# A change to a kernel

A Trainium2 kernel in raw Bass. Each change is traced through the code before it is run; then its result is given, and at the end why.

## The inputs

From the reference program:

~~~python
D_MODEL = 1024
BATCH = 1
SEQ = 128
DEPTH = 2
DEC_BATCH = 1
DEC_SEQ = 256
PAST_LEN = 128
GRID_W = 64
CHUNK = 128
Q_BLOCK = 128
EPS = 1e-6
H_SSD = 8
P_SSD = 64
D_SSD = H_SSD * P_SSD
G_SSD = 2
N_SSD = 64
CONV_W = 5
CONV_DIM = D_SSD + 2 * G_SSD * N_SSD
SSD_PROJ = D_SSD + CONV_DIM + 2 * H_SSD
H_RET = 4
DK_RET = 64
DV_RET = 64
D_RET = H_RET * DV_RET
RET_PROJ = 2 * H_RET * DK_RET + 2 * H_RET * DV_RET
H_MLA = 4
Q_RANK = 256
KV_RANK = 128
NOPE_DIM = 64
ROPE_DIM = 32
V_DIM = 64
D_MLA = H_MLA * V_DIM
MLA_PROJ = Q_RANK + KV_RANK + ROPE_DIM
ROPE_BASE = 10000.0
D_MIX = D_SSD + D_RET + D_MLA
D_IN = SSD_PROJ + RET_PROJ + MLA_PROJ
D_FF = -(-8 * D_MODEL // (3 * 256)) * 256
kernel_name = 'hybrid_ssd_retention_mla_diffusion_step'
~~~

The reference program's inputs, by name, type and shape:

~~~text
x_prompt: float32 [1, 128, 1024]
x_sample: float32 [1, 256, 1024]
c: float32 [1, 1024]
state_ssd: float32 [1, 2, 2, 8, 64, 64]
state_ret: float32 [1, 2, 2, 4, 64, 64]
cache_mla_ckv: float32 [1, 2, 128, 128]
cache_mla_krope: float32 [1, 2, 128, 32]
c_ctx: float32 [1024]
w_ada: float32 [2, 1024, 6144]
b_ada: float32 [2, 6144]
norm1_w: float32 [2, 1024]
w_in: float32 [2, 1024, 2736]
ssd_conv_w: float32 [2, 5, 768]
ssd_conv_b: float32 [2, 768]
ssd_dt_bias: float32 [2, 2, 8]
ssd_A_log: float32 [2, 2, 8]
ssd_D: float32 [2, 8]
ssd_norm_w: float32 [2, 512]
ret_decay_logit: float32 [2, 2, 4]
ret_gn_w: float32 [2, 256]
mla_q_norm_w: float32 [2, 256]
mla_w_uq: float32 [2, 256, 384]
mla_kv_norm_w: float32 [2, 128]
mla_w_ukv: float32 [2, 128, 512]
w_out: float32 [2, 1024, 1024]
norm2_w: float32 [2, 1024]
ffn_w1: float32 [2, 1024, 5632]
ffn_w2: float32 [2, 2816, 1024]
final_norm_w: float32 [1024]
~~~

## The kernel

This version passes the check below. Parts that the changes do not touch are left out, as marked.

~~~python
from contextlib import ExitStack
import numpy as np
import concourse.bass as bass
from concourse import mybir
F32 = mybir.dt.float32
F32R = mybir.dt.float32r
BF16 = mybir.dt.bfloat16
ALU = mybir.AluOpType
ACT = mybir.ActivationFunctionType
AX_X = mybir.AxisListType.X
P = 128
D = 1024
KD = D // P
DEPTH = 2
CTX, LAT = 128, 256
T = CTX + LAT
NCH = T // P
EPS = 1e-6
HS, HSG, NS = 8, 4, 64
HR, HM = 4, 4
RANKQ, RANKKV, ROPE, NOPE = 256, 128, 32, 64
DFF = 2816
KF = DFF // P
# ... lines 24 to 30 left out
BLK = KD * 2 * P
N_WIN, N_WOUT, N_F1, N_F2 = 11, 4, KF, 2 * KD
KW2 = KD // 2
F2BLK = KH2 * P
NB = N_WIN + N_WOUT + N_F1 + N_F2
TB = T + 2
FFN = N_WIN + N_WOUT
DOWN = FFN + N_F1
PART_TILES = 8
# ... lines 40 to 51 left out
(C_N2, C_CW, C_CB, C_SN, C_GN, C_QN, C_KN, C_DSK, C_DTB, C_ALOG, C_LGB, C_LGC, C_H0S, C_H0R, C_CKV, C_KR,
 C_UQ, C_UKV, SMALLW) = columns(KD, CONVW * 6, 6, 4, 2, 2, 1, 4, 16, 16, 8, 4, 512, 256, P, P, 768, 512)
(K_ID, K_ONE, K_EPS, K_BADA, K_FN, K_COND, K_N1, K_SUM, EARLY) = columns(P, P, 1, DEPTH * 48, KD, 2 * KD, DEPTH * KD, 2)
(K_U, K_L, K_SU, K_SL, K_BD, K_PF, K_PB, K_IP, K_IB, K_COS, K_SIN, K_PERM, K_PC, K_SEL, CONSTW) = \
    [EARLY + w for w in columns(*[P] * 9, LAT, LAT, NOPE + ROPE, 2, HS)]
# ... lines 57 to 63 stand in the diff
def program(nc, x_d, const_d, small_d, win_d, wdt_d, wout_d, wf1_d, wf2_d, wada0_d, wada_d, y_d, sssd_d, sret_d, ckv_d, kr_d):
    with ExitStack() as ctx:
        def sb(name, shape, dt=F32, stack=ctx):
            return stack.enter_context(nc.sbuf_tensor(name, shape, dt))
# ... lines 68 to 84 left out
        w_used = sem("w_used")
# ... lines 86 to 110 left out
        cc_ready = sem("cc_ready")
# ... lines 112 to 117 left out
        gsq_ready = sem("gsq_ready")
        ms_ready = sem("ms_ready")
        ln_ready = sem("ln_ready")
        y0_ready = sem("y0_ready")
        rstd_ready = sem("rstd_ready")
# ... lines 123 to 125 left out
        u_raw = sem("u_raw")
        u_ready = sem("u_ready")
# ... lines 128 to 148 left out
        qsc_ready = sem("qsc_ready")
# ... lines 150 to 153 left out
        ssd_y = sem("ssd_y")
        gates_ready = sem("gates_ready")
        ssd_gated = sem("ssd_gated")
# ... lines 157 to 159 left out
        kv_ready = sem("kv_ready")
        rvt_ready = sem("rvt_ready")
        rst_ps = sem("rst_ps")
        ret_state = sem("ret_state")
        rscore_ps = sem("rscore_ps")
        rprob_ready = sem("rprob_ready")
        qr_ready = sem("qr_ready")
        ry_ps = sem("ry_ps")
        ry_taken = sem("ry_taken")
        mu_ps = sem("mu_ps")
        centred = sem("centred")
        qn_ready = sem("qn_ready")
        ck_ready = sem("ck_ready")
        krot_ps = sem("krot_ps")
        kr_ready = sem("kr_ready")
        kh_rope = sem("kh_rope")
        q_ps = sem("q_ps")
        q_taken = sem("q_taken")
        rot_ps = sem("rot_ps")
        q_ready = sem("q_ready")
# ... lines 180 to 190 left out
        mix_src = sem("mix_src")
# ... lines 192 to 198 left out
        hid_lo_ready = sem("hid_lo_ready")
        y_ready = sem("y_ready")
        dve_step = sem("dve_step")
        stored = sem("stored")
        stage_in, ada_in = (stage_in0, stage_in1), (ada_in0, ada_in1, ada_in2, ada_in3)
        x = sb("x", [P, KD, T])
        h_hi, h_lo = sb("h_hi", [P, KD, TB], F32R), sb("h_lo", [P, KD, TB], F32R)
        shifted = sb("shifted", [P, 2, 2, 2])
        stage = sb("stage", [P, 2, BLK])
        whi, wlo = sb("whi", [P, 2, BLK], F32R), sb("wlo", [P, 2, BLK], F32R)
        dthi, dtlo = sb("dthi", [P, P], F32R), sb("dtlo", [P, P], F32R)
        adas = sb("adas", [P, 4, BLK // 2])
        small = sb("small", [P, SMALLW])
# ... lines 212 to 217 left out
        nv, ny, nt = (sb(n, [P, 2, T]) for n in ("nv", "ny", "nt"))
# ... lines 219 to 222 left out
        ps = ctx.enter_context(nc.psum_tensor("ps", [P, 8, 512], F32))
# ... lines 224 to 231 left out
        with ExitStack() as region:
# ... lines 233 to 243 left out
            late = sb("late", [P, 512], F32, region)[:]
# ... lines 245 to 250 left out
            with ExitStack() as part:
# ... lines 252 to 255 left out
                stm = sb("stm", [P, 2, 2, P], F32, part)
                with ExitStack() as edge:
                    ec = sb("ec", [P, 2, HSG, P], F32, edge)
                    cstack = sb("cstack", [P, 2, LAT], F32, edge)
                gsq = sb("gsq", [P, 4, T], F32, part)
# ... lines 261 to 266 stand in the diff
            kvt, qr = xt, (ew[:, :, 0:2, :], stm)
            rp = ew[:, :, 2:4, :]
            vtr = [stm[:, b].rearrange("p g i -> p (g i)") for b in range(2)]
            ry, ry2 = (xt[:].rearrange("p c n -> p (c n)")[:, b * 2 * T:(b + 1) * 2 * T]
                       .rearrange("p (m t) -> p m t", m=2) for b in range(2))
            with ExitStack() as part:
                kh = sb("kh", [P, HM, 512], F32, part)
                sb("attention_gap", [P, 6 * CONVT + NCH * 512 - HM * 512], F32, part)
# ... lines 275 to 281 stand in the diff
                mix_b2 = sb("mix_b2", [P, 2, T], F32R, part)
            mix_t = [(h_hi[:, k, 0:T], h_lo[:, k, 0:T]) for k in range(KW2)] + [
                (mix_b[:, k, :], mix_b[:, KW2 + k, :] if k < 2 else mix_b2[:, k - 2, :])
                for k in range(KW2)]
# ... lines 286 to 290 left out
        def cc(k, n=P):
            return const[:, k:k + n]
        def sc(k, n=1):
            return small[:, k:k + n]
# ... lines 295 to 298 left out
        ident, ones = cc(K_ID), cc(K_ONE)
        tri = (cc(K_U), cc(K_L))
        after = (cc(K_SL), cc(K_SU))
        eps = cc(K_EPS, 1)
        STATE_JOBS = ((0, 0), (0, 1), (1, 0), (2, 1))
# ... lines 304 to 310 left out
        def _(sp):
            def load_ada(p, k, w=1):
                for half in range(w):
                    b = k * w + half
                    sp.wait_ge(ada_used, p * KD + b + 1)
                    sp.dma_start(adas[:, b % 4, :], wada_d[(p - 2) * KD + b]).then_inc(ada_in[b % 4], 16)
            def load_w(L, n, src, width=BLK, i=0, per=0):
                j = slot(L, n)
                sp.wait_ge(w_split, i * per + (L * NB + n + 1))
                sp.dma_start(stage[:, j, 0:width], src).then_inc(stage_in[j], 16)
            def load_dt(L):
                if L:
                    sp.wait_ge(hid_lo_ready, L * KF)
                sp.dma_start(dt_stage, wdt_d[L]).then_inc(dt_in, 16)
            def load_win(L, n):
                load_w(L, n, win_d[L * N_WIN + n])
            sp.dma_start(const[:, 0:EARLY], const_d[:, 0:EARLY]).then_inc(const_in, 16)
            sp.dma_start(x[:, 0:KD // 2, :], x_d[:, 0:KD // 2, :]).then_inc(x_in0, 16)
            for L in range(DEPTH):
# ... lines 330 to 332 left out
                if L == 0:
                    sp.wait_ge(ada0_in[4], 16)
                    sp.dma_start(small[:], small_d[0]).then_inc(small_in, 16)
                    sp.wait_ge(ada0_in[6], 16)
                    sp.dma_start(const[:, EARLY:CONSTW], const_d[:, EARLY:CONSTW]).then_inc(rest_in, 16)
                for k in ADA_BESIDE[0]:
                    load_ada(L * 6 + 2, k)
                for n in range(2, N_WIN):
# ... lines 341 to 343 left out
                    if n == 7:
                        sp.wait_ge(ssd_state, L * 3 + 1)
                        sp.dma_start(sssd_d[L], sout[:].rearrange("p a b -> p (a b)")).then_inc(stored, 16)
# ... lines 347 to 350 left out
                sp.wait_ge(ret_state, L * 4 + 2)
                sp.dma_start(sret_d[L], rout[:]).then_inc(stored, 16)
                sp.wait_ge(ck_ready, L * 3 + 3)
                sp.dma_start(ckv_d[L], ck[:, 0:CTX]).then_inc(stored, 16)
                sp.dma_start(kr_d[L], u[KR0:KR0 + ROPE, U_KR, 0:CTX]).then_inc(stored, 16)
# ... lines 356 to 362 left out
                if L + 1 < DEPTH:
                    sp.wait_ge(fact2, L * 2 + 2)
                    sp.dma_start(small[:], small_d[L + 1]).then_inc(small_in, 16)
                with sp.Fori(1, L * 2 + (N_F1 // 2 - 4)) as i:
# ... lines 367 to 373 stand in the diff
                with sp.Fori(0, N_F2 // 2) as i:
                    for j in range(2):
                        load_w(L, DOWN + j, wf2_d[L * N_F2 + i * 2 + j], F2BLK, i, 2)
            for k in range(0, KD, 2):
                sp.wait_ge(y_ready, k + 2)
                sp.dma_start(y_d[:, k:k + 2, :], sq[:, k:k + 2, :]).then_inc(stored, 16)
            sp.wait_ge(stored, 16 * (4 * DEPTH + KD // 2))
        @block.tensor
        def _(pe):
            mm, tp = nc.tensor.matmul, nc.tensor.transpose
# ... lines 384 to 392 left out
            def w_ready(L, n, i=0, per=0):
                pe.wait_ge(w_split, i * per + (L * NB + n + 3))
            def wide_block(L, n, b, i=0, width=TB):
# ... lines 396 to 399 left out
                last.then_inc(w_used, 1)
            def ada_block(p, k, w=1):
                for half in range(w):
                    b = k * w + half
                    pe.wait_ge(ada_in[b % 4], p * 32 + 16 * (b // 4) - 48)
                    for j in range(4):
                        last = mm(ps[j * CW:(j + 1) * CW, 4, half * 256:half * 256 + 256], cond[:, k, :],
                                  adas[:, b % 4, j * 256:(j + 1) * 256], start=(b == 0), stop=(b == w * KD - 1))
                    last.then_inc(ada_used, 1)
# ... lines 409 to 413 left out
            def sum_squares(summed, total, squared, newest):
# ... lines 415 to 417 left out
                mm(ps[:, 7, 0:T], ones, newest, start=False, stop=True).then_inc(ms_ready, 1)
            pe.sem_inc(w_used, 2)
# ... lines 420 to 488 left out
            for L in range(DEPTH):
# ... lines 490 to 529 left out
                pe.wait_ge(u_raw if L else u_ready, 4)
# ... lines 531 to 550 left out
                for c in range(NCH):
                    for g in range(2):
# ... lines 553 to 561 left out
                        for hh in range(HSG):
                            h = g * HSG + hh
                            for d in range(2):
                                i0 = (2 * c + d) * P
                                last = mm(ps[:, 5 + d, hh * P:hh * P + P], sel[:, h:h + 1].to_broadcast([P, P]),
                                          cumt[:, i0:i0 + P], start=True, stop=True)
# ... lines 568 to 573 stand in the diff
                            pe.wait_ge(u_ready, L * N_WIN + 6)
                            for cr in range(NCH):
                                for t in range(4):
# ... lines 577 to 580 left out
                        if g == 0 and c:
                            pe.wait_ge(ssd_y, L * 3 + c)
# ... lines 583 to 585 left out
                        for pair in range(2):
                            heads = (2 * pair, 2 * pair + 1)
                            outs = [ps[o:o + 64, 4, (2 * g + pair) * P:(2 * g + pair) * P + P] for o in (0, 64)]
                            for hh, out in zip(heads, outs):
                                h = g * HSG + hh
                                last = mm(out, xt[:, c, h * 64:h * 64 + 64], ew[:, q % 2, hh, :], start=True, stop=(c == 0))
                            if c:
                                for hh, out in zip(heads, outs):
# ... lines 594 to 619 stand in the diff
                        rows = slice((r % 2) * 64, (r % 2) * 64 + 64)
# ... lines 621 to 631 stand in the diff
                    for m in range(2):
                        outs = [(2 * m + o, ps[o * 64:o * 64 + 64, m, c * P:c * P + P]) for o in range(2)]
                        for r, out in outs:
                            last = mm(out, kvt[:, c, 256 + r * 64:320 + r * 64], rp[:, r % 2, r // 2, :], start=True,
                                      stop=(c == 0))
                        if c:
                            for r, out in outs:
                                last = mm(out, enter_r[c - 1][:, r * 64:r * 64 + 64], qr[c - 1][:, r // 2, r % 2, :], start=False, stop=True)
# ... lines 640 to 681 stand in the diff
                    if kt >= 2:
# ... lines 683 to 694 stand in the diff
                        w_ready(L, n)
                    for k in range(KW2):
                        last = split_mm(ps[:, b, 0:T], wtile(slot(L, n), (m % 4) * KW2 + k), mix_t[half * KW2 + k], k, KW2)
                    last.then_inc(w_used if m % 4 == 3 else wo_ps, 1)
                def keys(c):
                    return (0, 1) if c == 0 else (CTX, 3)
                for i in range(NATT + 3):
                    if i == 2:
                        ada_turn(L * TURNS + 2, 2)
                    if i < NATT:
                        c, h = ATT[i]
                        k0, nk = keys(c)
# ... lines 707 to 719 left out
                    if 0 <= i - 3:
                        a = i - 3
                        c, h = ATT[a]
# ... lines 723 to 728 stand in the diff
                        last.then_inc(my_ps, 1)
                    if 0 <= i - 3 < KD:
                        m = i - 3
                        if m == 0:
                            pe.wait_ge(mix_ready, L * KD + KW2)
# ... lines 734 to 737 left out
                def wout_part(m, k0, k1):
# ... lines 739 to 741 left out
                    if k1 == KW2:
                        last.then_inc(w_used if m % 4 == 3 else wo_ps, 1)
# ... lines 744 to 766 left out
                last.then_inc(w_used, 1)
# ... lines 768 to 804 left out
        def _(act):
# ... lines 806 to 815 left out
            def rstd(val, src, width, inv):
                act.wait_ge(ms_ready, val)
                act.wait_ge(rstd_ready, val)
                y = ny[:, 0:width, :]
                f(y, src, ACT.Ln, bias=eps, scale=inv).then_inc(ln_ready, 1)
                act.wait_ge(ln_ready, val)
                f(y, y, ACT.Exp, scale=-0.5).then_inc(y0_ready, 1)
# ... lines 823 to 863 left out
            for L in range(DEPTH):
# ... lines 865 to 894 left out
                def first_taps(t):
                    act.wait_ge(u_ready, L * N_WIN + t // 2 + 1)
                    for a in (t, t + 1):
                        f(v[:, a, :], upad[:, a, 0:CONVT], ACT.Copy, scale=sc(C_CW + a)).then_inc(tap_ready, 1)
# ... lines 899 to 907 left out
                f(expa[:], sc(C_ALOG, 16), ACT.Exp).then_inc(exps_ready, 1)
                act.wait_ge(abs_ready, L + 1)
                f(sps[:], spp[:], ACT.Exp, scale=-1.0).then_inc(exps_ready, 1)
# ... lines 911 to 918 left out
                f(cum[:].rearrange("p d c h -> p (d c h)"), ps[:, 5, 0:48], ACT.Copy).then_inc(cum_ready, 1)
                f(tedt[:].rearrange("p d c h -> p (d c h)"), ps[:, 5, 48:96], ACT.Exp).then_inc(cum_ready, 1)
                f(cd[:], ps[:, 5, 96:96 + HS], ACT.Exp).then_inc(cum_ready, 1)
                act.wait_ge(cumt_ps, L + 1)
                f(cumt[:], cum_rows, ACT.Copy).then_inc(cumt_hi, 1)
# ... lines 924 to 928 left out
                for c in range(NCH):
                    act.wait_ge(tr_ps, L * 4 + c + 1)
                    f(xt[:, c, :], ps[:, (6, 7, 0)[c], :], ACT.Copy).then_inc(tr_ready, 1)
# ... lines 932 to 935 left out
                for g in range(2):
                    rows = slice(g * 64, g * 64 + 64)
                    for half in range(2):
                        f(cstack[half * 64:half * 64 + 64, g, :], v[rows, 5, CS[1]:CS[1] + LAT], ACT.Copy).then_inc(cc_ready, 1)
                act.wait_ge(tr_ps, L * 4 + 4)
                f(bt[:].rearrange("p c n -> p (c n)"), ps[:, 5, P:P + T], ACT.Copy).then_inc(tr_ready, 1)
                for c in range(NCH):
                    for g in range(2):
                        q = 2 * c + g
                        if c:
                            act.wait_ge(row_ps, L * 6 + q + 1)
                            act.wait_ge(y_ps, L * 6 + q)
                            for d in range(2):
                                half = slice(d * 64, d * 64 + 64)
                                f(ec[half, g].rearrange("p h i -> p (h i)"), ps[half, 5 + d, :], ACT.Exp).then_inc(ec_ready, 1)
                        split_next(4 + q)
# ... lines 952 to 959 stand in the diff
                            win_out(10)
                            act.wait_ge(y_ps, L * 6 + 6)
                            act.wait_ge(kv_ps, L * 3 + NCH)
                            f(kvt[:, NCH - 1, :], ps[:, 5 + NCH - 1, :], ACT.Copy).then_inc(kv_ready, 1)
                        if q == 0:
                            act.wait_ge(rest_in, 16)
                            for d in range(2):
                                for r in range(HR):
                                    f(rmt[d][:, r % 2, r // 2, :], cc((K_PF, K_PB)[d]), ACT.Exp,
                                      scale=lg[:, d * HR + r:d * HR + r + 1])
                                for m in range(2):
                                    f(rq[d][:, m, :], cc((K_IP, K_IB)[d]), ACT.Exp,
                                      scale=lg[:, 8 + 2 * m + d:9 + 2 * m + d])
                                f(ter[:, d, :], lg[:, d * HR:d * HR + HR], ACT.Exp, scale=cc(K_PC + d, 1))
                            for d, half in enumerate(halves):
                                last = f(cdr[half], lg[half, d * HR:d * HR + HR], ACT.Exp, scale=float(P))
                            last.then_inc(rexp_ready, 1)
                act.wait_ge(u_ready, L * N_WIN + N_WIN)
# ... lines 978 to 1012 stand in the diff
                        act.wait_ge(max_ready, L * NATT + i + 1)
                        if i >= 2:
                            act.wait_ge(pt_ps, L * NATT + i - 1)
                        f(pr[:, i % 2, 0:nk * P], ps[:, i % 2, 0:nk * P], ACT.Exp, bias=att[:, 1, i:i + 1], scale=SCALE,
                          accum_out=att[:, 2, i:i + 1]).then_inc(p_exp, 1)
                    if i >= 2:
# ... lines 1019 to 1023 left out
                        f(pt[:, a % 2, 0:nk * P], ps[:, 2 + a % 2, 0:nk * P], ACT.Copy).then_inc(pt_ready, 1)
# ... lines 1025 to 1037 left out
                for k in range(KD):
                    act.wait_ge(x_ready, L * 24 + k + 2 + KD)
                    scaled_high(k, 32)
                    square(k)
# ... lines 1042 to 1048 stand in the diff
                        ffn_tile(L, i, j, BLK)
                for j in range(2):
                    ffn_tile(L, N_F1 // 2 - 1, j, F2BLK)
                def down_square(t):
# ... lines 1053 to 1057 left out
                    f(nv[:, t % 2, :], x[:, t, :], ACT.Square).then_inc(sq_ready, 1)
                use_exp_and_ln()
                if L + 1 < DEPTH:
                    act.wait_ge(fact1, 2)
                    act.wait_ge(w_used, L * NB + DOWN + 2)
# ... lines 1063 to 1074 left out
        def _(dve):
            steps = [0]
            tt, ts, stt = nc.vector.tensor_tensor, nc.vector.tensor_scalar, nc.vector.scalar_tensor_tensor
            def step(ins):
                steps[0] += 1
                ins.then_inc(dve_step, 1)
                dve.wait_ge(dve_step, steps[0])
            def split_lo(L, n, width=BLK, i=0, per=0):
                g = L * NB + n
                dve.wait_ge(w_hi, i * per + (g + 1))
                tt(wlo[:, g % 2, 0:width], stage[:, g % 2, 0:width], whi[:, g % 2, 0:width].bitcast(F32), ALU.subtract)\
                    .then_inc(w_split, 1)
            def split_dt(L):
                dve.wait_ge(dt_hi, L + 1)
                tt(dtlo[:], dt_stage, dthi[:].bitcast(F32), ALU.subtract).then_inc(dt_split, 1)
# ... lines 1090 to 1092 left out
            def ada_mod(turn, p, w=1, bank=4):
                dve.wait_ge(ada_tr, turn + 1)
                for half in range(w):
                    for st in range(2):
                        t0 = (p + half) * PART_TILES
# ... lines 1098 to 1102 left out
            def rstd(val, src, width, inv):
                n, y, t = nv[:, 0:width, :], ny[:, 0:width, :], nt[:, 0:width, :]
                dve.wait_ge(ln_ready, val)
                ts(n, src, -0.5 * inv, -0.5 * EPS, ALU.mult, ALU.add)
                dve.wait_ge(y0_ready, val)
                step(tt(t, y, y, ALU.mult))
                step(tt(t, t, n, ALU.mult))
                stt(n, t, 1.5, y, ALU.add, ALU.mult).then_inc(rstd_ready, 1)
                dve.wait_ge(rstd_ready, val + 1)
# ... lines 1112 to 1122 left out
            def mix_low(L, k, src):
                dve.wait_ge(mix_hi, L * KD + k + 1)
                tt(mix_t[k][1], src, mix_t[k][0].bitcast(F32), ALU.subtract).then_inc(mix_ready, 1)
# ... lines 1126 to 1137 left out
            def mixer_gates(L):
                dve.wait_ge(mod_ready, L * TURNS + 3)
                nc.vector.tensor_copy(modl[:, 16:24, :], mod[:, base(L, 16), :]).then_inc(gate1_ready, 1)
                dve.wait_ge(gate1_ready, L + 1)
# ... lines 1142 to 1196 left out
            for L in range(DEPTH):
# ... lines 1198 to 1307 left out
                for c in range(NCH):
                    for g in range(2):
# ... lines 1310 to 1340 left out
                        if q == 1:
# ... lines 1342 to 1346 left out
                            tt(rm, rmt[0], rmt[1], ALU.add).then_inc(rmat_ready, 1)
                            ts(ter[:], ter[:], 0.125, None, ALU.mult).then_inc(rmat_ready, 1)
# ... lines 1349 to 1357 left out
                def ret_end(s):
                    c, d = STATE_JOBS[s]
                    dve.wait_ge(rst_ps, L * 4 + s + 1)
# ... lines 1361 to 1363 left out
                    else:
                        last = tt(enter_r[1 - d][half], enter_r[1 - d][half], ps[half, 5 + s % 2, 0:256], ALU.add)
                    last.then_inc(ret_state, 1)
                def ret_probs(c):
                    dve.wait_ge(rscore_ps, L * 3 + c + 1)
                    if c:
# ... lines 1370 to 1377 stand in the diff
                    z = u[:, U_Z:U_Z + 4, t0:t1]
                    tt(z, z, v[:, 0:4, c0:c0 + t1 - t0], ALU.mult).then_inc(ssd_gated, 1)
                ret_end(2)
# ... lines 1381 to 1420 stand in the diff
                        dve.wait_ge(q_ready, L * 2 + hp)
                    q = qh[rrow, 2 * hp:2 * hp + 2, CTX:T]
# ... lines 1423 to 1428 stand in the diff
                        m = i - 1
                        dve.wait_ge(gates_ready, L * 2 + 2)
                        step(stt(ry[:, m, :], ry[:, m, :], sc(C_GN + m), nv[:, m, :], ALU.mult, ALU.mult))
                        tt(ry[:, m, :], ry[:, m, :], u[:, U_G + m, :], ALU.mult).then_inc(mix_src, 1)
# ... lines 1433 to 1436 left out
                    if i < NATT:
# ... lines 1438 to 1440 left out
                        ts(att[:, 1, i:i + 1], att[:, 0, i:i + 1], -SCALE, None, ALU.mult).then_inc(max_ready, 1)
                    if i >= 1:
# ... lines 1443 to 1447 left out
                        ts(w, w, att[:, 3, a:a + 1], None, ALU.mult).then_inc(p_ready, 1)
# ... lines 1449 to 1459 left out
                for m in range(KD):
# ... lines 1461 to 1464 left out
                        scaled_low(L * 16 + KD + m, m - 1, 32)
                    if m == 5:
# ... lines 1467 to 1473 stand in the diff
                    shifted_from(j, 2 * j)
                    tt(t[:], ps[:, 2 * j:2 * j + 2, 0:T], over(nv[:, 0, :], 2), ALU.mult).then_inc(up_raw, 1)
                    split_lo(L, FFN + j + 2, width, i, 2)
                    dve.wait_ge(silu_ready, L * N_F1 + i * 2 + (j + 1))
                    for st, t0, t1 in streams:
# ... lines 1479 to 1496 left out
                if L + 1 < DEPTH:
                    dve.wait_ge(mod_ready, (L + 1) * TURNS + 2)
                    nc.vector.tensor_copy(modl[:, 0:8, :], mod[:, base(L + 1, 0), :]).then_inc(fact1, 1)
                    stt(modl[:, 8:16, :], mod[:, base(L + 1, 8), :], 1.0, spread(cc(K_N1 + (L + 1) * KD, KD), 2, [P, KD]),
                        ALU.add, ALU.mult).then_inc(fact1, 1)
                for j in range(2):
                    ffn_tile(N_F1 // 2 - 1, j, F2BLK)
                for t in range(KD):
# ... lines 1505 to 1510 left out
                    dve.wait_ge(w_used, L * NB + DOWN + 2 * t + 1 + 3)
# ... lines 1512 to 1518 left out
            for k in range(KD):
                stt(sq[:, k, :], x[:, k, :], cc(K_FN + k, 1), nv[:, 0, :], ALU.mult, ALU.mult).then_inc(y_ready, 1)
        @block.gpsimd
        def _(pool):
            g = nc.gpsimd
            dtv = dts[:, 0:48].rearrange("p (c d h) -> p c d h", c=NCH, d=2)
            for L in range(DEPTH):
                pool.wait_ge(abs_ready, L + 1)
                g.tensor_copy(late, small[:, C_H0S:C_H0S + 512]).then_inc(h0_copied, 1)
# ... lines 1528 to 1620 left out
def kernel(x_prompt, x_sample, c, state_ssd, state_ret, cache_mla_ckv, cache_mla_krope, c_ctx, w_ada, b_ada, norm1_w,
# ... lines 1622 to 1628 left out
    def tiles(a):
# ... lines 1630 to 1661 left out
    small = cat([
# ... lines 1663 to 1668 left out
        arr(mla_w_ukv).reshape(n, P, HM, 2, 64).transpose(0, 1, 3, 2, 4).reshape(n, P, 512)], axis=2)
# ... lines 1670 to 1691 left out
~~~

## The check

Each version is built for the chip and then run in the instruction-level simulator with its race detector on. The run must end, and the outputs must be finite and agree with the reference within bounds. A version can fail by a data race, a semaphore race, a deadlock, NaN or inf, wrong values, a read of memory that it has not written, or a refusal by the build. The simulator fills memory that was never written with NaN and refuses most reads of bytes that still belong to an earlier tile.

## Change 1, to the kernel above

~~~diff
--- before.py
+++ after.py
@@ -57,7 +57,7 @@
 U_RQ, U_RK, U_RV, U_MQ, U_CKV, U_KR, U_Z, U_G = 0, 2, 4, 6, 8, 9, 10, 14
 KR0 = NOPE
 CUMR = (0, 64, 96)
-RSTD = 6
+RSTD = 5
 SUMS = KD - 2
 ATT = [(c, h) for c in range(NCH) for h in range(HM)]
 NATT = len(ATT)
@@ -261,6 +261,7 @@
                 cumt = sb("cumt", [P, 2 * T], BF16, part)
                 vte = [a[:, d].rearrange("p h i -> p (h i)") for a in (ew, amat) for d in range(2)]
             lat = slice(LATC + 2, LATC + 2 + LAT)
+            rt = late.rearrange("p (a t) -> p a t", a=2)
             rmt = [upad[:, 2 * d:2 * d + 2, lat].rearrange("p o (m i) -> p o m i", m=2) for d in range(2)]
             rm = upad[:, 4:6, lat].rearrange("p o (m i) -> p o m i", m=2)
             rq = [upad[:, 2 * d:2 * d + 2, 2:2 + CTX] for d in range(2)]
@@ -275,7 +276,7 @@
                 ck = sb("ck", [P, 512], F32, part)
                 kr = sb("kr", [P, 512], F32, part)
                 vm = sb("vm", [P, 4, 256], F32, part)
-                rt = sb("rt", [P, 2, LAT], F32, part)
+                sb("rotation_gap", [P, 2, LAT], F32, part)
                 qh = sb("qh", [P, HM, T], F32, part)
             with ExitStack() as part:
                 sb("mix_gap", [P, 6 * CONVT + 2 * T], F32, part)
@@ -367,7 +368,7 @@
                     load_up(i)
                 for t in range(3 - 2 * L):
                     load_up(t + L * 2 + N_F1 // 2 - 4)
-                    sp.wait_ge(rstd_ready, L * RSTD + 7)
+                    sp.wait_ge(rstd_ready, L * RSTD + 6)
                     for k in range(KD):
                         load_ada(t + L * 6 + 5, k)
                 load_up(N_F1 // 2 - 1)
@@ -568,6 +569,11 @@
                         last.then_inc(row_ps, 1)
                         win_block(L, 5 + q)
                         if q == 5:
+                            pe.wait_ge(gsq_ready, L * 4 + 2)
+                            pe.wait_ge(u_raw if L else u_ready, 10)
+                            for m in range(3):
+                                last = mm(ps[:, m // 2, 0:T], ones, gsq[:, m, :], start=(m != 1), stop=(m != 0))
+                            last.then_inc(ms_ready, 1)
                             pe.wait_ge(seg_ready, L * 6 + 6)
                             pe.wait_ge(ec_ready, L * 8 + 8)
                             pe.wait_ge(stm_ready, L * 12 + 12)
@@ -594,26 +600,18 @@
                                     s0 = (g * HSG + hh) * 64
                                     last = mm(out, enter[c - 1][:, s0:s0 + 64], ec[:, g, hh, :], start=False, stop=True)
                         last.then_inc(y_ps, 1)
-                def mean_square(n, tiles):
-                    pe.wait_ge(gsq_ready, L * 4 + n)
-                    for m, src in enumerate(tiles):
-                        last = mm(ps[:, 7, 0:T], ones, src, start=(m == 0), stop=(m == len(tiles) - 1))
-                    last.then_inc(ms_ready, 1)
-                for s, (c, d) in enumerate(STATE_JOBS):
-                    pe.wait_ge(kv_ready, L * 3 + max(c + 1, min(s + 1, 2)))
-                    pe.wait_ge(rvt_ready, L * 4 + s + 1)
-                    if s >= 2:
-                        pe.wait_ge(ret_state, L * 4 + s - 1)
-                    for r in range(HR):
-                        last = mm(ps[d * 64:d * 64 + 64, 5 + s % 2, r * 64:r * 64 + 64],
-                                  kvt[:, c, r * 64:r * 64 + 64], vtr[s % 2][:, r * 64:r * 64 + 64], start=True, stop=True)
-                    last.then_inc(rst_ps, 1)
-                pe.wait_ge(ssd_y, L * 3 + 3)
-                ada_block(L * 6 + 3, 0, 2)
-                ada_block(L * 6 + 3, 1, 2)
-                pe.wait_ge(ret_state, L * 4 + 4)
-                pe.wait_ge(u_ready, L * N_WIN + N_WIN)
-                for c in range(NCH):
+                def ret_states(jobs):
+                    for s in jobs:
+                        c, d = STATE_JOBS[s]
+                        pe.wait_ge(kv_ready, L * 3 + max(c + 1, min(s + 1, 2)))
+                        pe.wait_ge(rvt_ready, L * 4 + s + 1)
+                        if s >= 2:
+                            pe.wait_ge(ret_state, L * 4 + s - 1)
+                        for r in range(HR):
+                            last = mm(ps[d * 64:d * 64 + 64, 5 + s % 2, r * 64:r * 64 + 64],
+                                      kvt[:, c, r * 64:r * 64 + 64], vtr[s % 2][:, r * 64:r * 64 + 64], start=True, stop=True)
+                        last.then_inc(rst_ps, 1)
+                def ret_scores(c):
                     if c:
                         pe.wait_ge(rprob_ready, L * 3 + c)
                     for r in range(HR):
@@ -621,11 +619,7 @@
                         last = mm(ps[:, 2 + r % 2, (r // 2) * P:(r // 2) * P + P], u[rows, U_RK + r // 2, c * P:c * P + P],
                                   u[rows, U_RQ + r // 2, c * P:c * P + P], start=True, stop=True)
                     last.then_inc(rscore_ps, 1)
-                    if c:
-                        pe.wait_ge(rstd_ready, L * RSTD + 2 + c)
-                    mean_square(c + 1, ([gsq[:, m, :] for m in range(4)], [gsq[:, m, :] for m in range(2)],
-                                        [gsq[:, 2, :]])[c])
-                    ada_block(L * 6 + 3, 2 + c, 2)
+                def ret_values(c):
                     pe.wait_ge(rprob_ready, L * 3 + c + 1)
                     if c:
                         pe.wait_ge(qr_ready, L * 8 + 4 * c)
@@ -640,42 +634,53 @@
                     last.then_inc(ry_ps, 1)
                 hrow = slice(0, NOPE + ROPE)
                 perm = const[hrow, K_PERM:K_PERM + NOPE + ROPE]
-                mm(ps[hrow, 5, 0:LAT], perm, u[hrow, U_KR, CTX:T], start=True, stop=True).then_inc(krot_ps, 1)
-                pe.wait_ge(ry_taken, L + 1)
-                for m in range(2):
-                    last = mm(ps[:, m, 0:T], cc(K_BD), ry[:, m, :], start=True, stop=True)
-                last.then_inc(mu_ps, 1)
-                ada_block(L * 6 + 3, 5, 2)
+                ret_states((0, 1))
+                pe.wait_ge(ssd_y, L * 3 + 3)
+                ada_block(L * 6 + 3, 0, 2)
+                ada_block(L * 6 + 3, 1, 2)
                 pe.wait_ge(qn_ready, L * 2 + 2)
-                pe.wait_ge(rprob_ready, L * 3 + 3)
                 for h in range(HM):
-                    if h == 2:
-                        pe.wait_ge(centred, L + 1)
-                        pe.wait_ge(gsq_ready, L * 4 + 4)
-                        for m in range(2):
-                            last = mm(ps[:, m, 0:T], cc(K_BD), ry2[:, m, :], start=True, stop=True)
-                        last.then_inc(ms_ready, 1)
                     if h >= 2:
                         pe.wait_ge(q_taken, L * HM + h - 1)
                     for k in range(2):
                         c0 = C_UQ + k * 384 + h * 96
-                        last = mm(ps[0:96, 2 + h % 2, 0:T], small[:, c0:c0 + 96], u[:, U_MQ + k, :],
+                        last = mm(ps[0:96, h % 2, 0:T], small[:, c0:c0 + 96], u[:, U_MQ + k, :],
                                   start=(k == 0), stop=(k == 1))
                     last.then_inc(q_ps, 1)
-                ada_block(L * 6 + 3, 6, 2)
-                pe.wait_ge(kr_ready, L * 3 + 3)
+                ret_states((2, 3))
+                pe.wait_ge(u_ready, L * N_WIN + N_WIN)
+                ret_scores(0)
+                mm(ps[hrow, 7, 0:LAT], perm, u[hrow, U_KR, CTX:T], start=True, stop=True).then_inc(krot_ps, 1)
+                ada_block(L * 6 + 3, 2, 2)
+                pe.wait_ge(ret_state, L * 4 + 4)
                 pe.wait_ge(q_taken, L * HM + HM)
                 for h in range(HM):
                     last = mm(ps[hrow, 5 + h // 2, (h % 2) * LAT:(h % 2) * LAT + LAT], perm, qh[hrow, h, CTX:T],
                               start=True, stop=True)
                     if h % 2:
                         last.then_inc(rot_ps, 1)
+                ret_values(0)
+                ret_scores(1)
+                pe.wait_ge(gsq_ready, L * 4 + 3)
+                pe.wait_ge(kr_ready, L * 3 + 3)
+                for m in range(4):
+                    last = mm(ps[:, 7, 0:T], ones, gsq[:, m, :], start=(m == 0), stop=(m == 3))
+                last.then_inc(ms_ready, 1)
+                ret_values(1)
+                ret_scores(2)
+                ada_block(L * 6 + 3, 3, 2)
+                ret_values(2)
+                ada_block(L * 6 + 3, 4, 2)
                 pe.wait_ge(ck_ready, L * 3 + 3)
                 for hp in range(2):
                     c0 = C_UKV + hp * 128
                     mm(ps[:, 2 + hp, 0:512], small[:, c0:c0 + 128], ck[:, 0:512], start=True, stop=True).then_inc(k_ps, 1)
+                pe.wait_ge(ry_taken, L + 1)
+                for m in range(2):
+                    last = mm(ps[:, m, 0:T], cc(K_BD), ry[:, m, :], start=True, stop=True)
+                last.then_inc(mu_ps, 1)
                 wv = small[:, C_UKV + 256:C_UKV + 512]
-                pe.wait_ge(rstd_ready, L * RSTD + 5)
+                pe.wait_ge(rstd_ready, L * RSTD + 4)
                 for kt in range(4):
                     if kt == 1:
                         pe.wait_ge(k_ready, L * HM + 2)
@@ -683,12 +688,18 @@
                         pe.wait_ge(vm_ready, L * 4 + kt - 1)
                     mm(ps[:, 2 if kt % 2 else 7, 0:256], ck[:, kt * P:kt * P + P], wv, start=True, stop=True)\
                         .then_inc(vm_ps, 1)
+                ada_block(L * 6 + 3, 5, 2)
+                pe.wait_ge(q_ready, L * 2 + 2)
+                pe.wait_ge(centred, L + 1)
+                pe.wait_ge(gsq_ready, L * 4 + 4)
+                for m in range(2):
+                    last = mm(ps[:, 5 + m, 0:T], cc(K_BD), ry2[:, m, :], start=True, stop=True)
+                last.then_inc(ms_ready, 1)
+                ada_block(L * 6 + 3, 6, 2)
                 ada_block(L * 6 + 3, 7, 2)
-                pe.wait_ge(q_ready, L * 2 + 2)
                 pe.wait_ge(kh_rope, L + 1)
                 pe.wait_ge(k_ready, L * HM + HM)
                 pe.wait_ge(vm_ready, L * 4 + 4)
-                pe.wait_ge(rstd_ready, L * RSTD + 6)
                 def wout_tile(half, m, b):
                     n = N_WIN + 2 * half + m // 4
                     if m % 4 == 0:
@@ -723,6 +734,8 @@
                         k0, nk = keys(c)
                         pe.wait_ge(pt_ready, L * NATT + a + 1)
                         o = (h % 2) * 64
+                        if a == 0:
+                            pe.wait_ge(rstd_ready, L * RSTD + 5)
                         for kt in range(nk):
                             last = mm(ps[o:o + 64, 5 + h // 2, c * P:c * P + P], vm[:, k0 // P + kt, h * 64:h * 64 + 64],
                                       pt[:, a % 2, kt * P:kt * P + P], start=(kt == 0), stop=(kt == nk - 1))
@@ -952,8 +965,17 @@
                         act.wait_ge(seg_ready, L * 6 + q + 1)
                         w = ew[:, q % 2].rearrange("p h i -> p (h i)")
                         f(w, w, ACT.Exp).then_inc(e_ready, 1)
+                        if q == 5:
+                            f(gsq[:, 0:2, :], u[:, U_MQ:U_MQ + 2, :], ACT.Square).then_inc(gsq_ready, 1)
+                            f(gsq[:, 2, :], u[:, U_CKV, :], ACT.Square).then_inc(gsq_ready, 1)
                         win_out(4 + q)
                         if q == 5:
+                            act.wait_ge(ms_ready, L * RSTD + 2)
+                            act.wait_ge(rstd_ready, L * RSTD + 2)
+                            f(ny[:, 0, :], ps[:, 0, 0:T], ACT.Ln, bias=eps, scale=1.0 / RANKQ)
+                            f(ny[:, 1, :], ps[:, 1, 0:T], ACT.Ln, bias=eps, scale=1.0 / RANKKV).then_inc(ln_ready, 1)
+                            act.wait_ge(ln_ready, L * RSTD + 2)
+                            f(ny[:], ny[:], ACT.Exp, scale=-0.5).then_inc(y0_ready, 1)
                             for cr in range(NCH - 1):
                                 act.wait_ge(kv_ps, L * 3 + cr + 1)
                                 f(kvt[:, cr, :], ps[:, 5 + cr, :], ACT.Copy).then_inc(kv_ready, 1)
@@ -978,35 +1000,29 @@
                 f(u[:, U_Z:U_Z + 4, :], u[:, U_Z:U_Z + 4, :], ACT.Silu).then_inc(gates_ready, 1)
                 f(u[:, U_G:U_G + 2, :], u[:, U_G:U_G + 2, :], ACT.Silu).then_inc(gates_ready, 1)
                 use_exp_and_ln()
-                act.wait_ge(ssd_gated, L * 2 + 2)
-                f(gsq[:], u[:, U_Z:U_Z + 4, :], ACT.Square).then_inc(gsq_ready, 1)
                 rrow = slice(KR0, KR0 + ROPE)
                 f(ck[:, P:2 * P], sc(C_CKV, P), ACT.Copy).then_inc(ck_ready, 1)
                 f(kr[rrow, 0:CTX], u[rrow, U_KR, 0:CTX], ACT.Copy).then_inc(kr_ready, 1)
                 f(kr[rrow, CTX:2 * P], small[rrow, C_KR:C_KR + P], ACT.Copy).then_inc(kr_ready, 1)
+                for h in range(HM):
+                    act.wait_ge(q_ps, L * HM + h + 1)
+                    f(qh[0:96, h, :], ps[0:96, h % 2, 0:T], ACT.Copy).then_inc(q_taken, 1)
+                act.wait_ge(ssd_gated, L * 2 + 2)
+                f(gsq[:], u[:, U_Z:U_Z + 4, :], ACT.Square).then_inc(gsq_ready, 1)
                 split_hi(L, N_WIN + 1)
-                rstd(L * RSTD + 2, ps[:, 7:8, 0:T], 1, 1.0 / (HS * 64))
-                f(gsq[:, 0:2, :], u[:, U_MQ:U_MQ + 2, :], ACT.Square).then_inc(gsq_ready, 1)
-                f(gsq[:, 2, :], u[:, U_CKV, :], ACT.Square).then_inc(gsq_ready, 1)
+                rstd(L * RSTD + 3, ps[:, 7:8, 0:T], 1, 1.0 / (HS * 64))
                 act.wait_ge(w_used, L * NB + N_WIN + 2)
                 for k in range(4):
                     mix_high(L, k, u[:, U_Z + k, :])
-                rstd(L * RSTD + 3, ps[:, 7:8, 0:T], 1, 1.0 / RANKQ)
-                rstd(L * RSTD + 4, ps[:, 7:8, 0:T], 1, 1.0 / RANKKV)
-                for h in range(HM):
-                    act.wait_ge(q_ps, L * HM + h + 1)
-                    f(qh[0:96, h, :], ps[0:96, 2 + h % 2, 0:T], ACT.Copy).then_inc(q_taken, 1)
-                    if h == 0:
-                        act.wait_ge(centred, L + 1)
-                        f(ry2[:], ry[:], ACT.Square).then_inc(gsq_ready, 1)
-                    if h == 1:
-                        rstd(L * RSTD + 5, ps[:, 0:2, 0:T], 2, 1.0)
                 for h in range(HM):
                     act.wait_ge(k_ps, L * 2 + h // 2 + 1)
                     f(kh[0:64, h, :], ps[h % 2 * 64:h % 2 * 64 + 64, 2 + h // 2, 0:512], ACT.Copy).then_inc(k_ready, 1)
                 for kt in range(4):
                     act.wait_ge(vm_ps, L * 4 + kt + 1)
                     f(vm[:, kt, :], ps[:, 2 if kt % 2 else 7, 0:256], ACT.Copy).then_inc(vm_ready, 1)
+                act.wait_ge(centred, L + 1)
+                f(ry2[:], ry[:], ACT.Square).then_inc(gsq_ready, 1)
+                rstd(L * RSTD + 4, ps[:, 5:7, 0:T], 2, 1.0)
                 for i in range(NATT + 2):
                     if i < NATT:
                         nk = 1 if ATT[i][0] == 0 else 3
@@ -1042,7 +1058,7 @@
                     if k == 4:
                         split_hi(L, FFN)
                 split_hi(L, FFN + 1)
-                rstd(L * RSTD + 6, ps[:, 7:8, 0:T], 1, 1.0 / D)
+                rstd(L * RSTD + 5, ps[:, 7:8, 0:T], 1, 1.0 / D)
                 nc.scalar.preload_act_table(ACT.Silu)
                 with act.Fori(0, N_F1 // 2 - 1) as i:
                     for j in range(2):
@@ -1370,8 +1386,23 @@
                         dve.wait_ge(ry_ps, L * 3 + c)
                     tt(rp[:], ps[:, 2:4, 0:256].rearrange("p o (m i) -> p o m i", m=2), rm, ALU.mult)\
                         .then_inc(rprob_ready, 1)
+                n, y, t = nv[:], ny[:], nt[:]
+                dve.wait_ge(ln_ready, L * RSTD + 2)
+                for m, rank in enumerate((RANKQ, RANKKV)):
+                    ts(nv[:, m, :], ps[:, m, 0:T], -0.5 / rank, -0.5 * EPS, ALU.mult, ALU.add)
+                dve.wait_ge(y0_ready, L * RSTD + 2)
+                step(tt(t, y, y, ALU.mult))
+                step(tt(t, t, n, ALU.mult))
+                stt(n, t, 1.5, y, ALU.add, ALU.mult).then_inc(rstd_ready, 1)
+                dve.wait_ge(rstd_ready, L * RSTD + 3)
+                for m in range(2):
+                    q = u[:, U_MQ + m, :]
+                    stt(q, q, sc(C_QN + m), nv[:, 0, :], ALU.mult, ALU.mult).then_inc(qn_ready, 1)
                 ret_end(0)
                 ret_end(1)
+                for k0, t0, t1 in ((0, 0, CTX), (2 * P, CTX, T)):
+                    stt(ck[:, k0:k0 + t1 - t0], u[:, U_CKV, t0:t1], sc(C_KN), nv[:, 1, t0:t1], ALU.mult, ALU.mult)\
+                        .then_inc(ck_ready, 1)
                 dve.wait_ge(ssd_y, L * 3 + 3)
                 dve.wait_ge(gates_ready, L * 2 + 1)
                 for c0, t0, t1 in ((0, 0, CTX), (LATC, CTX, T)):
@@ -1381,40 +1412,15 @@
                 ret_end(3)
                 dve.wait_ge(rmat_ready, L * 2 + 2)
                 ret_probs(0)
-                split_lo(L, N_WIN + 1)
-                rstd(L * RSTD + 2, ps[:, 7:8, 0:T], 1, 1.0 / (HS * 64))
-                for m in range(4):
-                    z = u[:, U_Z + m, :]
-                    stt(z, z, sc(C_SN + m), nv[:, 0, :], ALU.mult, ALU.mult).then_inc(mix_src, 1)
-                ret_probs(1)
-                dve.wait_ge(mix_src, L * 6 + 4)
-                rstd(L * RSTD + 3, ps[:, 7:8, 0:T], 1, 1.0 / RANKQ)
-                for m in range(2):
-                    q = u[:, U_MQ + m, :]
-                    stt(q, q, sc(C_QN + m), nv[:, 0, :], ALU.mult, ALU.mult).then_inc(qn_ready, 1)
-                ret_probs(2)
-                for m in range(4):
-                    mix_low(L, m, u[:, U_Z + m, :])
-                dve.wait_ge(qn_ready, L * 2 + 2)
-                dve.wait_ge(ry_ps, L * 3 + 3)
-                nc.vector.tensor_copy(ry[:], ps[:, 0:2, 0:T]).then_inc(ry_taken, 1)
-                rstd(L * RSTD + 4, ps[:, 7:8, 0:T], 1, 1.0 / RANKKV)
-                for k0, t0, t1 in ((0, 0, CTX), (2 * P, CTX, T)):
-                    stt(ck[:, k0:k0 + t1 - t0], u[:, U_CKV, t0:t1], sc(C_KN), nv[:, 0, t0:t1], ALU.mult, ALU.mult)\
-                        .then_inc(ck_ready, 1)
-                dve.wait_ge(mu_ps, L + 1)
-                tt(ry[:], ry[:], ps[:, 0:2, 0:T], ALU.subtract).then_inc(centred, 1)
                 rrow = slice(KR0, KR0 + ROPE)
                 cos, sin = const[rrow, K_COS:K_COS + LAT], const[rrow, K_SIN:K_SIN + LAT]
                 dve.wait_ge(krot_ps, L + 1)
-                tt(rt[rrow, 0, :], ps[rrow, 5, 0:LAT], sin, ALU.mult)
+                tt(rt[rrow, 0, :], ps[rrow, 7, 0:LAT], sin, ALU.mult)
                 step(tt(kr[rrow, 256:512], u[rrow, U_KR, CTX:T], cos, ALU.mult))
                 tt(kr[rrow, 256:512], kr[rrow, 256:512], rt[rrow, 0, :], ALU.add).then_inc(kr_ready, 1)
                 dve.wait_ge(kr_ready, L * 3 + 3)
+                dve.wait_ge(ssd_gated, L * 2 + 2)
                 nc.vector.tensor_copy(kh[rrow, :, :], over(kr[rrow, :], HM)).then_inc(kh_rope, 1)
-                mixer_gates(L)
-                dve.wait_ge(ck_ready, L * 3 + 3)
-                rstd(L * RSTD + 5, ps[:, 0:2, 0:T], 2, 1.0)
                 for hp in range(2):
                     dve.wait_ge(rot_ps, L * 2 + hp + 1)
                     if hp:
@@ -1423,6 +1429,25 @@
                     tt(rt[rrow], ps[rrow, 5 + hp, :].rearrange("p (h t) -> p h t", h=2), over(sin, 2), ALU.mult)
                     step(tt(q, q, over(cos, 2), ALU.mult))
                     tt(q, q, rt[rrow], ALU.add).then_inc(q_ready, 1)
+                ret_probs(1)
+                split_lo(L, N_WIN + 1)
+                dve.wait_ge(qn_ready, L * 2 + 2)
+                dve.wait_ge(ck_ready, L * 3 + 3)
+                rstd(L * RSTD + 3, ps[:, 7:8, 0:T], 1, 1.0 / (HS * 64))
+                ret_probs(2)
+                for m in range(4):
+                    z = u[:, U_Z + m, :]
+                    stt(z, z, sc(C_SN + m), nv[:, 0, :], ALU.mult, ALU.mult).then_inc(mix_src, 1)
+                dve.wait_ge(ry_ps, L * 3 + 3)
+                nc.vector.tensor_copy(ry[:], ps[:, 0:2, 0:T]).then_inc(ry_taken, 1)
+                for m in range(4):
+                    mix_low(L, m, u[:, U_Z + m, :])
+                dve.wait_ge(mu_ps, L + 1)
+                dve.wait_ge(ry_taken, L + 1)
+                tt(ry[:], ry[:], ps[:, 0:2, 0:T], ALU.subtract).then_inc(centred, 1)
+                mixer_gates(L)
+                dve.wait_ge(mix_src, L * 6 + 4)
+                rstd(L * RSTD + 4, ps[:, 5:7, 0:T], 2, 1.0)
                 ada_rows(L * 6 + 3, 2)
                 for i in range(NATT + 1):
                     if i in (1, 2):
@@ -1467,7 +1492,7 @@
                         split_lo(L, FFN)
                 scaled_low(L * 16 + 2 * KD, KD - 1, 32)
                 split_lo(L, FFN + 1)
-                rstd(L * RSTD + 6, ps[:, 7:8, 0:T], 1, 1.0 / D)
+                rstd(L * RSTD + 5, ps[:, 7:8, 0:T], 1, 1.0 / D)
                 def ffn_tile(i, j, width):
                     t = (ny, nt)[j]
                     dve.wait_ge(w_used, L * NB + i * 2 + (FFN + j + 3))
~~~

### Trace

1. Hunks in order.
 - `RSTD` 6→5.
 - `rt` becomes a view of `late` ([P,2,256] = 512 words). A gap keeps the attention layout.
 - SP waits `rstd_ready` L*5+6.
 - PE at q==5 adds three sum matmuls from `gsq[:, 0..2]` into banks 0 and 1, with waits on `gsq_ready` +2 and `u_raw`/`u_ready` 10.
 - The PE retention section is split into `ret_states`, `ret_scores` and `ret_values`. Query matmuls move to banks 0/1, krot to bank 7, mu stays in 0/1, variance goes to 5/6.
 - The `rstd_ready` +5 wait moves to a==0.
 - ACT at q==5 adds squares into `gsq[:, 0:2]` and `gsq[:, 2]`, then a two-row Ln/Exp into `ny`.
 - The later ACT order changes: query copies come first, then the SSD square, and the retention rstd comes last. Its FFN rstd becomes +5.
 - DVE does the two-row rstd early, then the reordered rope and mix steps. Its FFN rstd becomes +5.

2. Counts of `rstd`. Each call with `val` waits for `rstd_ready` val and leaves val+1. Per layer the calls are norm1=1, q/kv=2, SSD=3, retention=4, FFN=5. For L=0 the FFN leaves 6, which SP awaits as L*5+6. For L=1, norm1 is 6 and SP awaits 11. `ms_ready` likewise rises once at each of the five. The constant agrees.

3. Counts of `gsq_ready`. The two early squares give 1 and 2, the SSD square 3, `ry2` 4. PE waits are +2, +3, +4 in that order, so they match. For L=1 the base is 4.

4. PSUM flags of the new sums. For m=0 start is True and stop False on bank 0; for m=1 start is False and stop True on bank 0; for m=2 both are True on bank 1. The Trainium skill's PSUM page says the first matmul's flag clears the written bits of its bank. The groups lie in different banks, so neither clears the other.

5. Do banks 0/1 still hold a projection when the sums land? `win_block(L, 10)` is issued just before, and its bank choice is left out. The older wait on 4 ahead of the transposes that end in bank 0, and the new wait on 10, both suit odd blocks using banks 0/1 and block 10 using 2/3. `ret_scores(0)` into 2/3 follows the wait on N_WIN. Nothing printed contradicts this.

6. Does PE at q==5 deadlock on `gsq_ready`? ACT needs `row_ps` 6, issued before it, `y_ps` 5 from q=4, and `seg_ready` 6. None depends on the sums. `win_out(9)` follows the squares and in the first layer supplies the other wait. After that ACT waits `ms_ready`, which PE can issue. No cycle is visible.

7. Are the squares' inputs finished? By the order of the U offsets after three convolution blocks, U_MQ is block 6 and U_CKV block 7, drained by ACT at q=2 and q=3 in the first layer. At q=5 ACT has passed `act.wait_ge(y_ps, L * 6 + q)`, value 5. That means PE finished q=4's y matmuls, which consume `ew` after ACT's exp of q=4, an exp issued after `win_out(7)`. Given that mapping, the read is covered.

8. Are the squares' output bytes free? The allocation is:
 `with ExitStack() as edge: ec = sb("ec", [P, 2, HSG, P]...); cstack = sb("cstack", [P, 2, LAT]...)`
 followed, after edge closes, by `gsq = sb("gsq", [P, 4, T], F32, part)`. `ec` has 2*4*128 = 1024 words and `cstack` 512, in all 1536. `gsq` has 4*384 = 1536 words. Leaving the context frees the tensors, so `gsq` lies exactly over `ec` and `cstack`.
 `gsq[:, 0:2]` is words 0..767: all of `ec[:, 0]` (0..511) and heads 0,1 of `ec[:, 1]` (512..767). `gsq[:, 2]` is words 768..1151: heads 2,3 of `ec[:, 1]` and the first 128 words of `cstack[:, 0]`.

9. Is `ec[:, 1]` dead when the squares run? Formerly the first write of `gsq` followed `act.wait_ge(ssd_gated, L * 2 + 2)`, and DVE reaches that gating only after `ssd_y` 3, so all of SSD was finished. Now the squares follow `f(w, w, ACT.Exp).then_inc(e_ready, 1)` of q=5.
 For q=5, c=2 and g=1. ACT has just written `ec[half, 1]` for both halves. PE later runs `mm(out, enter[c - 1][:, s0:s0 + 64], ec[:, g, hh, :], ...)` with g=1, then `last.then_inc(y_ps, 1)` for value 6. ACT's wait on `y_ps` 6 comes after `win_out(10)`, so nothing holds the squares back. They destroy live operands for all four heads.
 `ec[:, 0]` was last read at q=4, and `y_ps` 5 closes that half.

10. Is this a race or an ordered overwrite? For PE alone the new `gsq_ready` wait puts its `ec` read after the squares, so that pair is ordered and simply wrong. A third party exists, however. ACT writes only exponentials into `ec` and copies C into `cstack`. The contraction with `enter` needs C times that exponential, so another engine must multiply `ec[:, 1]` by `cstack[:, 1]` at q=5, after `ec_ready` 8. Those lines are left out (1310 to 1340 are DVE's).
 ACT's only printed wait between its `ec` exps and the squares is `seg_ready` 6. Were the multiply issued before the seg signal, it would be ordered and the result would be F. Seg feeds ACT's critical exp and does not need `ec`, so seg first is the natural order, and the multiply then runs unordered against the squares on the same words. The engines have independent streams joined only by semaphores, per the Trainium skill's big-picture page, so nothing else orders them.

11. Remaining places.
 - Query banks 0/1 are drained by `q_taken` 4 before `ret_values(0)`.
 - The rope banks 5/6 follow `ret_state` 4.
 - Bank 7 passes from krot to SSD sums by `kr_ready` 3, then to vm by `rstd_ready` +4.
 - `mu` follows `ry_taken`. Scores in 0/1 follow `centred`.
 - Banks 5/6 pass from rope to variance by `q_ready` 2, then to PV by `rstd_ready` +5.
 - `rt` over `late` is written after `ssd_y` is seen on DVE. Its other users are partly left out.
 - `ry2` still has `centred` on ACT.

12. Weighing. The overlap of `gsq` with live `ec[:, 1]` happens in every layer on every schedule, so a pass is very unlikely. The first report is expected to be the race between ACT's early squares and the engine scaling `ec` at q=5. Overwritten operands for PE in the last chunk are the alternative if the hidden multiply precedes seg. The forecast is a data race.

Verdict before the run: it fails with a data race (chance of passing: 6 in 100).

### Result

The version failed with a data race.

~~~text
RaceCondition: Single-core race (core 0)
WRITE(gsq) without proper synchronization with prior op WRITE(ec) which is DVE instruction #227, but this WRITE is only synchronized with DVE instructions through #226.
Prior Instruction I-6612 : DVE TensorTensor wait:S[cc_ready]>=4 out=[dt.float32@ec_set+512:[[1024, 128], [1, 512]]] in=[dt.float32@ec_set+512:[[1024, 128], [1, 512]], dt.float32@cstack_set+384:[[512, 128], [0, 4], [1, 128]]] op=AluOpType.mult  update:S[qsc_ready]++1
Current Instruction I-5334 : ACT Activation out=[dt.float32@gsq_set:[[1536, 128], [1, 768]]] in=[dt.float32@u_set+2304:[[6144, 128], [1, 768]], 0, 1, 0] func=ActivationFunctionType.Square  update:S[gsq_ready]++1
~~~

## Trying a fix

Steps 8 to 10 found it: ACT I-5334 squares into `gsq` words 0..767, while DVE #227 (I-6612) multiplies `ec+512`; #226 is ACT's latest synchronization. Squares must follow `y_ps` 6, sums too. `qh` likely overlays `gsq`: SSD squares need other storage.

~~~diff
--- before.py
+++ after.py
@@ -570,9 +570,4 @@
                         win_block(L, 5 + q)
                         if q == 5:
-                            pe.wait_ge(gsq_ready, L * 4 + 2)
-                            pe.wait_ge(u_raw if L else u_ready, 10)
-                            for m in range(3):
-                                last = mm(ps[:, m // 2, 0:T], ones, gsq[:, m, :], start=(m != 1), stop=(m != 0))
-                            last.then_inc(ms_ready, 1)
                             pe.wait_ge(seg_ready, L * 6 + 6)
                             pe.wait_ge(ec_ready, L * 8 + 8)
@@ -636,4 +631,9 @@
                 perm = const[hrow, K_PERM:K_PERM + NOPE + ROPE]
                 ret_states((0, 1))
+                pe.wait_ge(gsq_ready, L * 4 + 2)
+                pe.wait_ge(u_raw if L else u_ready, 10)
+                for m in range(3):
+                    last = mm(ps[:, m // 2, 0:T], ones, gsq[:, m, :], start=(m != 1), stop=(m != 0))
+                last.then_inc(ms_ready, 1)
                 pe.wait_ge(ssd_y, L * 3 + 3)
                 ada_block(L * 6 + 3, 0, 2)
@@ -665,5 +665,5 @@
                 pe.wait_ge(kr_ready, L * 3 + 3)
                 for m in range(4):
-                    last = mm(ps[:, 7, 0:T], ones, gsq[:, m, :], start=(m == 0), stop=(m == 3))
+                    last = mm(ps[:, 7, 0:T], ones, (ny, nt)[m // 2][:, m % 2, :], start=(m == 0), stop=(m == 3))
                 last.then_inc(ms_ready, 1)
                 ret_values(1)
@@ -966,15 +966,6 @@
                         w = ew[:, q % 2].rearrange("p h i -> p (h i)")
                         f(w, w, ACT.Exp).then_inc(e_ready, 1)
-                        if q == 5:
-                            f(gsq[:, 0:2, :], u[:, U_MQ:U_MQ + 2, :], ACT.Square).then_inc(gsq_ready, 1)
-                            f(gsq[:, 2, :], u[:, U_CKV, :], ACT.Square).then_inc(gsq_ready, 1)
                         win_out(4 + q)
                         if q == 5:
-                            act.wait_ge(ms_ready, L * RSTD + 2)
-                            act.wait_ge(rstd_ready, L * RSTD + 2)
-                            f(ny[:, 0, :], ps[:, 0, 0:T], ACT.Ln, bias=eps, scale=1.0 / RANKQ)
-                            f(ny[:, 1, :], ps[:, 1, 0:T], ACT.Ln, bias=eps, scale=1.0 / RANKKV).then_inc(ln_ready, 1)
-                            act.wait_ge(ln_ready, L * RSTD + 2)
-                            f(ny[:], ny[:], ACT.Exp, scale=-0.5).then_inc(y0_ready, 1)
                             for cr in range(NCH - 1):
                                 act.wait_ge(kv_ps, L * 3 + cr + 1)
@@ -998,4 +989,12 @@
                             last.then_inc(rexp_ready, 1)
                 act.wait_ge(u_ready, L * N_WIN + N_WIN)
+                f(gsq[:, 0:2, :], u[:, U_MQ:U_MQ + 2, :], ACT.Square).then_inc(gsq_ready, 1)
+                f(gsq[:, 2, :], u[:, U_CKV, :], ACT.Square).then_inc(gsq_ready, 1)
+                act.wait_ge(ms_ready, L * RSTD + 2)
+                act.wait_ge(rstd_ready, L * RSTD + 2)
+                f(ny[:, 0, :], ps[:, 0, 0:T], ACT.Ln, bias=eps, scale=1.0 / RANKQ)
+                f(ny[:, 1, :], ps[:, 1, 0:T], ACT.Ln, bias=eps, scale=1.0 / RANKKV).then_inc(ln_ready, 1)
+                act.wait_ge(ln_ready, L * RSTD + 2)
+                f(ny[:], ny[:], ACT.Exp, scale=-0.5).then_inc(y0_ready, 1)
                 f(u[:, U_Z:U_Z + 4, :], u[:, U_Z:U_Z + 4, :], ACT.Silu).then_inc(gates_ready, 1)
                 f(u[:, U_G:U_G + 2, :], u[:, U_G:U_G + 2, :], ACT.Silu).then_inc(gates_ready, 1)
@@ -1009,5 +1008,6 @@
                     f(qh[0:96, h, :], ps[0:96, h % 2, 0:T], ACT.Copy).then_inc(q_taken, 1)
                 act.wait_ge(ssd_gated, L * 2 + 2)
-                f(gsq[:], u[:, U_Z:U_Z + 4, :], ACT.Square).then_inc(gsq_ready, 1)
+                f(ny[:], u[:, U_Z:U_Z + 2, :], ACT.Square)
+                f(nt[:], u[:, U_Z + 2:U_Z + 4, :], ACT.Square).then_inc(gsq_ready, 1)
                 split_hi(L, N_WIN + 1)
                 rstd(L * RSTD + 3, ps[:, 7:8, 0:T], 1, 1.0 / (HS * 64))
~~~

`y_ps` 6 now precedes the early squares, so `ec` is dead, and the sums follow PE's last SSD product. All increment counts stay. The SSD squares use `ny` and `nt`, whose earlier readers finished before `q_ps` 4 and whose next writers follow `ms_ready`. Left-out Pool waits and layouts, especially around `stm` and `late`, may conceal another fault of the reordered retention section. A pass is slightly likelier than a failure. Chance of passing: 57 in 100.

The patched version passed the check.

The pass confirms the overlap with `ec` as the reported fault; no chip ran the patched version. The patch cures it, giving up the early squares and Ln/Exp within q == 5: they now wait for `u_ready` 11 as well. For `y_ps` 6 to cover the DVE multiply too, PE must know that multiply complete before the products, for example by a wait for its `qsc_ready`; such a wait is not printed, and the pass shows only that the pair is now ordered. "Squares must follow `y_ps` 6" holds only while they stay in `gsq`; other storage would do too. The `qh` overlay is a guess at left-out allocations, and no run tested the `ny`/`nt` hunk alone.

## Why change 1 failed

The rule is that bytes shared by two tensors may be rewritten only after the last access to those bytes through the older one by every engine, in-place multiplies included. It follows from the engines being ordered only by semaphores, as the Trainium skill's big-picture page says. Before the change, `act.wait_ge(ssd_gated, L * 2 + 2)` kept the squares past all SSD work. A chip would be harmed: even in the order multiply then square, PE reads overwritten operands.

The trace in hindsight. Steps 8 and 9 decided it, and both hold. Step 10 rested on left-out DVE lines and on a guess that "seg first is the natural order"; the message confirms both the multiply by `cstack` and that ACT's waits did not cover it. Steps 5 and 7 also leaned on unseen lines. The result does not test step 5's early placement, since the patched version issues those sums after `ret_states((0, 1))`. It does not test step 7 either: `u_raw if L else u_ready` keeps two counts apart in the second layer, so a drained block need not be a finished one. No printed wait ahead of the squares at q == 5 asks for the `u_ready` of blocks 6 and 7, while the patched squares follow `u_ready` 11. Step 11 did not ask what lies under `qh`, which the change writes earlier than before; the pass does not settle whether that was a second fault. The patch leaves the `rt` view over `late` and the later bank hand-offs as the change made them, and the check passed with them.

To carry over. When a write into an overlaid buffer is moved earlier, work out in words which older tensor lies under it, and see that the write stays ordered after the last access to those words by every engine, in-place multiplies included.
